# A change to a kernel

A Trainium2 kernel in raw Bass. Each change is traced through the code before it is run; then its result is given, and at the end why.

## The inputs

From the reference program:

~~~python
D_MODEL = 1024
BATCH = 1
SEQ = 1024
DEPTH = 1
DEC_BATCH = 8
DEC_SEQ = 4
PAST_LEN = 8192
PAGE_SIZE = 128
N_META = 16
CONV_CH = D_MODEL // 2
SCONV_K = 3
GDN_HEADS = 4
GDN_DK = 128
GDN_DV = 128
GDN_CONV_K = 4
CHUNK = 64
FFN_HIDDEN = 4 * D_MODEL
EPS = 1e-6
QKV_W = GDN_HEADS * (2 * GDN_DK + GDN_DV)
O_B = 0
O_C = O_B + CONV_CH
O_H = O_C + CONV_CH
O_QKV = O_H + CONV_CH
O_G = O_QKV + QKV_W
O_A = O_G + GDN_HEADS * GDN_DV
O_BETA = O_A + GDN_HEADS
IN_W = O_BETA + GDN_HEADS
MIX_W = CONV_CH + GDN_HEADS * GDN_DV
kernel_name = 'hymba_shortconv_gated_deltanet_step'
_drawn_inputs = setup_inputs
def setup_inputs(seed: int = 0) -> dict:
    key = jax.random.key(seed)
    ks = jax.random.split(key, 20)
    nrm = jax.random.normal
    f32 = jnp.float32
    x_prompt = nrm(ks[0], (BATCH, SEQ, D_MODEL), f32)
    x_sample = nrm(ks[1], (DEC_BATCH, DEC_SEQ, D_MODEL), f32)
    state_conv_a = nrm(ks[2], (DEPTH, DEC_BATCH, SCONV_K - 1, CONV_CH), f32)
    state_conv_qkv = nrm(ks[3], (DEPTH, DEC_BATCH, GDN_CONV_K - 1, QKV_W), f32)
    state_ssm = 0.3 * nrm(ks[4], (DEPTH, DEC_BATCH, GDN_HEADS, GDN_DK, GDN_DV), f32)
    meta_tokens = nrm(ks[5], (N_META, D_MODEL), f32)
    norm_mix = 1.0 + 0.02 * nrm(ks[6], (DEPTH, D_MODEL), f32)
    w_in = nrm(ks[7], (DEPTH, D_MODEL, IN_W), f32) * D_MODEL ** -0.5
    conv_a_w = nrm(ks[8], (DEPTH, SCONV_K, CONV_CH), f32) * SCONV_K ** -0.5
    conv_qkv_w = nrm(ks[9], (DEPTH, GDN_CONV_K, QKV_W), f32) * GDN_CONV_K ** -0.5
    a_log = jnp.log(jax.random.uniform(ks[10], (DEPTH, GDN_HEADS), f32, 1.0, 16.0))
    dt = jnp.exp(jax.random.uniform(ks[11], (DEPTH, GDN_HEADS), f32, np.log(1e-3), np.log(1e-1)))
    dt_bias = dt + jnp.log(-jnp.expm1(-dt))
    gdn_norm = 1.0 + 0.02 * nrm(ks[12], (DEPTH, GDN_DV), f32)
    w_out = nrm(ks[13], (DEPTH, MIX_W, D_MODEL), f32) * MIX_W ** -0.5
    norm_ffn = 1.0 + 0.02 * nrm(ks[14], (DEPTH, D_MODEL), f32)
    w_up = nrm(ks[15], (DEPTH, D_MODEL, FFN_HIDDEN), f32) * D_MODEL ** -0.5
    w_down = nrm(ks[16], (DEPTH, FFN_HIDDEN, D_MODEL), f32) * FFN_HIDDEN ** -0.5
    norm_final = 1.0 + 0.02 * nrm(ks[17], (D_MODEL,), f32)
    return {'x_prompt': x_prompt, 'x_sample': x_sample, 'state_conv_a': state_conv_a,
            'state_conv_qkv': state_conv_qkv, 'state_ssm': state_ssm, 'meta_tokens': meta_tokens,
            'norm_mix': norm_mix, 'w_in': w_in, 'conv_a_w': conv_a_w, 'conv_qkv_w': conv_qkv_w,
            'a_log': a_log, 'dt_bias': dt_bias, 'gdn_norm': gdn_norm, 'w_out': w_out,
            'norm_ffn': norm_ffn, 'w_up': w_up, 'w_down': w_down, 'norm_final': norm_final}
def setup_inputs(seed=0):
    import zlib
    import numpy as np
    out = dict(_drawn_inputs(seed))
    spreads = {}
    factors = {'gdn_norm': 8.0, 'norm_ffn': 3.591, 'norm_final': 2.87}
    for name, (base, spread) in spreads.items():
        noise = np.random.default_rng([zlib.crc32(name.encode()), seed]).standard_normal(out[name].shape)
        drawn = base * np.exp(spread * noise) if base else spread * noise
        out[name] = __import__('jax').numpy.asarray(drawn.astype(out[name].dtype))
    for name, factor in factors.items():
        out[name] = (out[name] * factor).astype(out[name].dtype)
    return out
~~~

## The kernel

This version passes the check below. Parts that the changes do not touch are left out, as marked.

~~~python
from contextlib import ExitStack
import numpy as np
import concourse.bass as bass
from concourse import mybir
ALU = mybir.AluOpType
ACT = mybir.ActivationFunctionType
AX = mybir.AxisListType
F32 = mybir.dt.float32
F32R = mybir.dt.float32r
P = 128
D = 1024
KT = D // P
SEQ, META, NSEQ, LSEQ = 1024, 16, 8, 4
NH = 4
# ... lines 15 to 17 left out
EPS = 1e-6
NS = NSEQ * LSEQ
C0 = NS + META
NT = 1 + SEQ // P
TOK = C0 + SEQ
# ... lines 23 to 28 stand in the diff
O_G = O_QKV + QKVW
O_A = O_G + NH * P
FAR_BELOW = -1e30
SOLVED, SOLVED_SMALL = 32, 16
LEVELS = (5, 6)
# ... lines 34 to 59 left out
def tile_cols(t):
    return (0, C0) if t == 0 else (C0 + (t - 1) * P, P)
def kept_cols(t):
    return (0, NS) if t == 0 else (NS + (t - 1) * P, P)
NG = NH * (NT - 1)
def constants():
    j, i = np.arange(P)[:, None], np.arange(P)[None, :]
    seq = np.where(np.arange(C0) < NS, np.arange(C0) // LSEQ, NSEQ)
    same = seq[:, None] == seq[None, :]
# ... lines 69 to 75 left out
    main[:16, o:o + 2 * NH] = np.tile(np.eye(8), (2, 1))
    row = np.arange(2 * NG)[:, None] % NG
    main[:2 * NG, o + 2 * NH:o + 2 * NH + NT - 1] = np.where(row // NH == np.arange(NT - 1)[None, :], -1, 0)
    main[:2 * NG, o + 2 * NH + NT - 1:] = row % NH == np.arange(NH)[None, :]
# ... lines 80 to 90 left out
def build(nc, x_prompt, x_sample, state_conv_a, state_conv_qkv, state_ssm, meta_tokens, norm_mix, w_in,
# ... lines 92 to 95 left out
    with ctx:
        NY, NSQ = 5, 6
        SLOT = TOK * 4
        R1 = 16512
        RK = R1 + 16 * SLOT
        RYA = RK + 8 * SLOT
# ... lines 102 to 107 left out
        at = {"small": RS}
        def place(name, shape, dt, offset):
            return nc.alloc_sbuf_tensor_at(name, shape, dt, offset=offset)
# ... lines 111 to 118 left out
        def sem(name):
            return ctx.enter_context(nc.semaphore(name))
        ps_pair = [ctx.enter_context(nc.psum_tensor(f"banks{i}", [P, 2, 512], F32)) for i in range(4)]
        ps = [ps_pair[i // 2][:, i % 2, :] for i in range(8)]
        xh = place("xn_high", [P, KT, TOK], F32R, R1)
        xl = place("xn_low", [P, KT, TOK], F32R, R1 + KT * SLOT)
        kf = place("k_feat", [P, NH, TOK], F32, RK)
        vf = place("v_feat", [P, NH, TOK], F32, RK + 16 * SLOT)
        qf = place("q_feat", [P, NH, TOK], F32, RQ)
        ya_h = place("ya_high", [P, NH, TOK], F32R, RYA)
        ya_l = place("ya_low", [P, NH, TOK], F32R, RYA + 4 * SLOT)
        yb_h = place("yb_high", [P, NH, TOK], F32R, RK + 4 * SLOT)
        yb_l = place("yb_low", [P, NH, TOK], F32R, RK)
        hT = place("hT", [P, KT, TOK], F32, RK + 16 * SLOT)
# ... lines 133 to 140 left out
        op_h = [place(f"op_high{i}", [P, 4, HALF], F32R, a) for i, a in enumerate(SLOTS)]
        op_l = [place(f"op_low{i}", [P, 4, HALF], F32R, a + OPB // 2) for i, a in enumerate(SLOTS)]
        op_raw = [place(f"op_raw{i}", [P, 4, HALF], F32, a + OPB // 2) for i, a in enumerate(SLOTS)]
        FIRST_AT = [SLOTS[1 + x // 2] + OPB // 2 * (x % 2) for x in range(NP)]
        op0_h = [place(f"op_first_high{x}", [P, 2, HALF], F32R, a) for x, a in enumerate(FIRST_AT)]
        op0_l = [place(f"op_first_low{x}", [P, 2, HALF], F32R, a + OPB // 4) for x, a in enumerate(FIRST_AT)]
        op0_raw = [place(f"op_first_raw{x}", [P, 2, HALF], F32, a + OPB // 4) for x, a in enumerate(FIRST_AT)]
# ... lines 148 to 153 left out
        x_big = place("x_tok", [P, NT - 1, D], F32, RYA)
        x_small = place("x_tok0", [P, D], F32, RZ)
        square_out = place("square_out", [P, D], F32, RK)
        rows_q = place("rows_q", [28, QKVW], F32, RG)
        rows_a = place("rows_a", [19, CONV], F32, RG + 6144)
        rows_n = place("rows_n", [16, P], F32, RG + 8192)
        ab_raw = place("ab_raw", [P, KT, 8], F32, RG + 3 * SLOT)
# ... lines 161 to 171 stand in the diff
        fold_ab = cm[0:16, 2 * P + 2 * C0:]
        g_picks = place("g_picks", [2 * NG, NT - 1 + NH], F32, RYA + 6 * SLOT + 192)
        tile_pick, head_pick = g_picks[:, 0:NT - 1], g_picks[:, NT - 1:]
        g_pick = place("g_pick", [2 * NG, NT - 1], F32R, RYA + 6 * SLOT + 128)
        g_twice = place("g_twice", [P, 2 * NG], F32, RYA + 6 * SLOT + 256)
        g_high = place("g_high", [2 * NG, P], F32R, RYA + 6 * SLOT + 512)
        g_low = place("g_low", [2 * NG, P], F32R, RYA + 6 * SLOT + 1024)
        g_spread = place("g_spread", [2 * NG, NH * P], F32R, RYA + 7 * SLOT + 1536)
        one = small("one", [P, 1])
# ... lines 181 to 208 left out
        lev = {k: cg[:, P // 2 * i:P // 2 * (i + 1)] for i, k in enumerate(LEVELS)}
# ... lines 210 to 218 left out
        Dm = [place(f"decay{i}", [P, NH * P], F32, RG + a * HB) for i, a in enumerate((0, 1, 4))]
        At_s = [place(f"At_spilled{i}", [P, NH * P], F32, RG + (2 + i) * HB) for i in range(2)]
        gate = [place(f"gate_row{i}", [P, TOK], F32, RG + i * SLOT) for i in range(2)]
        vn = place("vn", [P, NH * P], F32, RG + 2 * SLOT)
        pb = {k: place(f"pairs{k}", [P, NH * P], F32, RG + 2 * SLOT + (2 + i) * HB) for i, k in enumerate(LEVELS)}
        ahead_small = place("ahead_small", [P, C0], F32, RG + 2 * SLOT + 4 * HB)
        assert 4 * HB + 4 * C0 <= 2 * SLOT
        qk0 = place("qk0", [C0, NH * C0], F32, RG + 2 * SLOT + HB)
        RV = RK + 16 * SLOT
# ... lines 228 to 252 left out
        gate_d = scratch("gate_kept_rows", [NH, P, TOK])
        op_d = [scratch(f"ops_kept{b}", [NP, P, n, HALF]) for b, (_, n) in enumerate(BLOCKS)]
# ... lines 255 to 257 left out
        hsq = place("h_squares", [P, TOK], F32, RZ + XS)
        ROW = KEPT * 4
        up_at = (RING, FREE + XS)
        w_up_raw = [place(f"w_up_raw{i}", [P, KT, 2 * P], F32, a) for i, a in enumerate(up_at)]
        s_at = (FREE, FREE + XS + 8192)
        w_up_sum = [place(f"w_up_sum{i}", [P, 4, P], F32, a) for i, a in enumerate(s_at)]
# ... lines 264 to 271 left out
        assert 2 * OPB + 32768 <= 16 * SLOT and s_at[1] + 2048 <= R1
        u_buf = [place(f"u_rows{i}", [P, 2, KEPT], F32, RK + 3 * OPB + 2 * ROW * i) for i in range(2)]
        assert 3 * OPB + 4 * ROW <= 16 * SLOT
# ... lines 275 to 279 left out
        wx_raw = [place(f"w_last_raw{i}", [P, LT, 2 * P], F32, a) for i, a in enumerate(wx_at)]
        wx_l = [place(f"w_last_low{i}", [P, LT, 2 * P], F32R, a) for i, a in enumerate(wx_at)]
# ... lines 282 to 288 left out
        FIN = [t for g in LAST_GROUPS for t in GTILES[g] if t] + [0]
# ... lines 290 to 303 left out
        w_load = [sem("w_load0"), sem("w_load1")]
        w_high = sem("w_high"); w_low = sem("w_low"); acc_done = sem("acc_done")
        acc_read_act = sem("acc_read_act"); acc_read_dve = sem("acc_read_dve")
        z_hist = sem("z_hist"); conv_done = sem("conv_done"); silu_done = sem("silu_done")
        last_cols = sem("last_cols"); last_turned = sem("last_turned"); last_kept = sem("last_kept")
# ... lines 309 to 315 stand in the diff
        g_rows = sem("g_rows"); g_diff = sem("g_diff"); d_exp = sem("d_exp"); kk_made = sem("kk_made"); kk_kept = sem("kk_kept")
        spill_sent = [sem(f"spill_sent{i}") for i in range(5)]; at_sent = [sem("at_sent0"), sem("at_sent1")]
        gathered = sem("gathered"); gathered0 = sem("gathered0"); inverse_set = sem("inverse_set")
        solved = sem("solved"); solved_turned = sem("solved_turned"); solved0 = sem("solved0")
# ... lines 320 to 357 left out
        U_UNIT = {cx: u for u, cx in enumerate(U_SEQ)}
        D_UNIT = {bxp: len(U_SEQ) + u for u, bxp in enumerate(D_SEQ)}
        LAST0 = len(U_SEQ) + len(D_SEQ)
        U_SET = {cx: i for i, cx in enumerate(U_SETS)}
        D_SET = {bxp: len(U_SETS) + i for i, bxp in enumerate(D_SEQ)}
# ... lines 363 to 365 left out
        def unit_tables():
            pairs, reads = [], []
            for u, (c, x) in enumerate(U_SEQ):
# ... lines 369 to 523 left out
        def _(sp):
# ... lines 525 to 553 left out
            def slice_x(f):
# ... lines 555 to 560 left out
                cols, dst = slice(P * f, P * f + P), (xs0, xs)[f % 2]
                sp.dma_start(dst[0:NS, 0, :], xs_v[:, cols]).then_inc(x_slice[f % 2], 16)
                sp.dma_start(dst[:, 1:NT, :], xp_v[:, :, cols]).then_inc(x_slice[f % 2], 16)
# ... lines 564 to 581 left out
            def step(u):
# ... lines 583 to 608 left out
                if u == TILE0["k"]:
                    sp.wait_ge(norms_mid, 2)
# ... lines 611 to 690 left out
            def load_first_op(x):
# ... lines 692 to 694 left out
                sp.dma_start(op0_raw[x][:, :, :], op_d[0][KEPT_OPS.index(PRODUCTS[x][1])]).then_inc(op_load[x // 2 % 2], 16)
# ... lines 696 to 705 left out
            def load_part(b, m):
                k0, n = BLOCKS[b]
                dst = ((w_down_12, w_down_22) if b else (w_first_12, w_first_22))[m]
                sp.wait_ge(w_load[1], (A12_LOADED, A22_LOADED)[m][b] - 16 * n)
                for j in range(n):
                    sp.dma_start(dst[:, j, :, :], w_down_part_v[m, :, k0 + j, :, :]).then_inc(w_load[1], 16)
# ... lines 712 to 781 left out
        def _(pool):
# ... lines 783 to 790 left out
            def split_low(n):
# ... lines 792 to 794 left out
                pool.tensor_tensor(w_l[n % 2][:, :, :], w_raw[n % 2][:, :, :], w_h[n % 2][:, :, :].bitcast(F32),
                                   ALU.subtract).then_inc(w_low, 1)
            for t in range(NT):
                x_power(t)
                if t == 3:
                    pool.wait_ge(ab_hi, 1)
                    pool.tensor_tensor(ab_w[:, :, 8:16], ab_raw[:, :, :], ab_w[:, :, 0:8].bitcast(F32),
                                       ALU.subtract).then_inc(ab_lo, 1)
# ... lines 803 to 851 left out
            def beside():
                pool.wait_ge(norms_mid, 2)
                pool.wait_ge(silu_done, 2 * NH)
                pool.tensor_copy(wq[:, :, :, LSEQ:2 * LSEQ], qf[:, :, 0:NS].rearrange("p h (b r) -> p h b r", r=LSEQ))
                pool.memset(wsT[:, :, NS:C0], 0.0)
                pool.memset(qsT[:, :, NS:C0], 0.0).then_inc(q_beside, 1)
            def decay_states(h):
                pool.wait_ge(sample_made, 1)
# ... lines 860 to 868 stand in the diff
                    history(n)
                if n == 0:
                    pool.wait_ge(x_low, 3 * KT)
                    pick_column()
# ... lines 873 to 897 left out
            def up_sum(c):
                pool.wait_ge(w_load[c % 2], W_UP[c])
                pool.tensor_tensor(up_source(c, "S1"), up_part(c, "A21"), up_part(c, "A22"), ALU.add).then_inc(s_made, 1)
            def up_less_own(c):
                pool.wait_ge(s_made, S_MADE["up", c, "S1"])
                pool.tensor_tensor(up_source(c, "S2"), up_source(c, "S1"), up_part(c, "A11"), ALU.subtract).then_inc(s_made, 1)
            def up_difference(c):
                pool.wait_ge(s_made, S_MADE["up", c, "S1"])
                pool.tensor_tensor(up_part(c, "S3"), up_part(c, "A11"), up_part(c, "A21"), ALU.subtract).then_inc(s_made, 1)
            def up_rest(c):
                pool.wait_ge(s_made, S_MADE["up", c, "S2"])
                pool.tensor_tensor(up_part(c, "S4"), up_part(c, "A12"), up_source(c, "S2"), ALU.subtract).then_inc(s_made, 1)
            def up_low(c, x):
# ... lines 911 to 913 left out
                pool.tensor_tensor(set_l[s % 4][:, :, :], up_source_at(s), set_h[s % 4][:, :, :].bitcast(F32),
                                   ALU.subtract).then_inc(w_low, 1)
            def turned_low(name, j):
                pool.wait_ge(high_s, UP_HIGHS[name][j])
                pool.wait_ge(turned_s, 13 + j)
                pool.tensor_tensor(up_l[name][:, j, :], up_raw[name][:, j, :], up_h[name][:, j, :].bitcast(F32),
                                   ALU.subtract).then_inc(turned_low_s, 1)
# ... lines 921 to 954 left out
            def down_sum(b, pair):
                pool.wait_ge(w_load[0], HALF_LOADED[b])
                pool.wait_ge(w_load[1], A22_LOADED[b])
                pool.tensor_tensor(down_source(b, pair, "S1"), down_source(b, pair, "A21"), down_source(b, pair, "A22"),
                                   ALU.add).then_inc(s_made, 1)
            def down_difference(b, pair):
                pool.wait_ge(s_made, S_MADE[b, pair, "S1"])
                pool.tensor_tensor(down_source(b, pair, "S3"), down_source(b, pair, "A11"), down_source(b, pair, "A21"),
                                   ALU.subtract).then_inc(s_made, 1)
            def down_less_own(b, pair):
                pool.wait_ge(s_made, S_MADE[b, pair, "S1"])
                pool.tensor_tensor(down_source(b, pair, "S2"), down_source(b, pair, "S1"), down_source(b, pair, "A11"),
                                   ALU.subtract).then_inc(s_made, 1)
            def down_rest(b, pair):
                pool.wait_ge(s_made, S_MADE[b, pair, "S2"])
                pool.wait_ge(w_load[1], A12_LOADED[b])
                pool.tensor_tensor(down_source(b, pair, "S4"), down_source(b, pair, "A12"), down_source(b, pair, "S2"),
                                   ALU.subtract).then_inc(s_made, 1)
            def down_low(b, x, pair):
# ... lines 974 to 976 left out
                pool.tensor_tensor(down_set(b, set_l, s), down_source(b, pair, PRODUCTS[x][0]),
                                   down_set(b, set_h, s).bitcast(F32), ALU.subtract).then_inc(w_low, 1)
# ... lines 979 to 1001 left out
            for pair in range(PAIRS):
                pool.wait_ge(w_high, set_made(LAST_SET + pair))
                pool.tensor_tensor(wx_l[pair][:, :, :], wx_raw[pair][:, :, :], wx_h[pair][:, :, :].bitcast(F32),
                                   ALU.subtract).then_inc(w_low, 1)
# ... lines 1006 to 1010 left out
        def _(act):
# ... lines 1012 to 1014 left out
            def split_high(n):
# ... lines 1016 to 1018 left out
                act.activation(w_h[n % 2][:, :, :], w_raw[n % 2][:, :, :], ACT.Copy).then_inc(w_high, 1)
# ... lines 1020 to 1025 left out
            def keep_ab(g):
                c0, w = GROUPS[g]
                act.wait_ge(ab_made, g + 1)
                act.activation(abT[:, c0:c0 + w], ps[7 - g % 2][0:16, 0:w], ACT.Copy).then_inc(ab_kept, 1)
            for t in GTILES[0]:
# ... lines 1031 to 1033 left out
            for m in range(3 * KT):
                g, k = m // KT, m % KT
                c0, w = GROUPS[g]
                act.wait_ge(x_turned, m + 1)
                act.activation(xh[:, k, c0:c0 + w], ps[turn_bank(g, k)][:, 0:w], ACT.Copy,
                               scale=tn[:, k:k + 1]).then_inc(x_high, 1)
                if m == 3:
                    act.wait_ge(s_ahead, 16)
                    act.activation(ab_w[:, :, 0:8], ab_raw[:, :, :], ACT.Copy).then_inc(ab_hi, 1)
# ... lines 1043 to 1056 left out
            def g_exps():
# ... lines 1058 to 1063 left out
                act.activation(sc["egn"][:, :, :], sc["eg"][:, :, :], ACT.Copy, scale=-1.0).then_inc(g_exp, 1)
            def silu(n):
                kind, i, _ = IN_TILES[n]
                dst = {"k": kf, "q": qf, "v": vf}[kind][:, i, :]
                act.wait_ge(conv_done, n + 1)
                act.activation(dst, dst, ACT.Silu).then_inc(silu_done, 1)
            def square(j):
# ... lines 1071 to 1082 stand in the diff
                act.activation(n[:, :, :], n[:, :, :], ACT.Sqrt).then_inc(norms_root, 1)
            def evict(n, g):
                kind, i, _ = IN_TILES[n]
                c0, w = GROUPS[g]
                bank = in_bank(n, g)
                if kind in ("k", "q", "v"):
                    zb = z[n % 2]
                    dst = {"k": kf, "q": qf, "v": vf}[kind][:, i, :]
# ... lines 1091 to 1102 left out
                    if g == 0:
                        act.activation(zb[:, 0:56].rearrange("p (b r) -> p b r", r=7)[:, :, 3:7],
                                       bank[:, 0:NS].rearrange("p (b r) -> p b r", r=LSEQ), ACT.Copy)
                        act.activation(zb[:, 59:59 + w - NS], bank[:, NS:w], ACT.Copy)
                    else:
                        act.activation(zb[:, 59 + c0 - NS:59 + c0 - NS + w], bank[:, 0:w], ACT.Copy)
                    act.activation(dst[:, c0:c0 + w], bank[:, 0:w], ACT.Copy, scale=now).then_inc(acc_read_act, 1)
# ... lines 1110 to 1119 left out
                if kind == "C":
# ... lines 1121 to 1126 left out
                    act.activation(z[0][:, c0:c0 + w], bank[:, 0:w], ACT.Copy).then_inc(acc_read_act, 1)
            def conv_high(n, g):
# ... lines 1129 to 1133 left out
                act.activation(ya_h[:, i, c0:c0 + w], z[1][:, c0:c0 + w], ACT.Copy).then_inc(ya_high_s, 1)
# ... lines 1135 to 1188 left out
            def yb_high(t):
                c0, c = kept_cols(t)
                act.wait_ge(yb_full_s, t + 1)
                act.activation(yb_h[:, :, c0:c0 + c], ybt[:, :, 0:c], ACT.Copy).then_inc(yb_high_s, 1)
# ... lines 1193 to 1255 left out
            def keep_slice(f, g):
# ... lines 1257 to 1261 left out
                act.activation(hT[:, hrow(f), c0:c0 + w], ps[6 + m % 2][:, 0:w], ACT.Copy).then_inc(x_slice_kept, 1)
# ... lines 1263 to 1277 left out
            def turned_high(name, j):
                act.wait_ge(turned_s, 4 * ("T1", "T3", "T2", "T4").index(name) + j + 1)
                act.activation(up_h[name][:, j, :], up_raw[name][:, j, :], ACT.Copy).then_inc(high_s, 1)
            def up_set_high(c, x):
# ... lines 1282 to 1286 left out
                act.activation(set_h[s % 4][:, :, :], up_source(c, name), ACT.Copy).then_inc(w_high, 1)
# ... lines 1288 to 1353 left out
            def down_set_high(b, x, pair):
# ... lines 1355 to 1364 left out
                act.activation(down_set(b, set_h, s), down_source(b, pair, name), ACT.Copy).then_inc(w_high, 1)
            def first_op_high(x):
                act.wait_ge(op_load[x // 2 % 2], FIRST_LOADS[x // 2])
                act.activation(op0_h[x][:, :, :], op0_raw[x][:, :, :], ACT.Copy).then_inc(high_s, 1)
            def op_high(o):
                i = op_slot(o)
                act.wait_ge(op_load[o % 2], op_loads(o))
                act.activation(op_h[i][:, :, :], op_raw[i][:, :, :], ACT.Copy).then_inc(high_s, 1)
            def last_u_high(i):
                act.wait_ge(acc_done, done(D_UNIT[1, 0, PAIRS - 1]))
                act.activation(u_h[:, i, :], u_buf[i // 2][:, i % 2, :], ACT.Copy).then_inc(u_squared, 1)
# ... lines 1376 to 1403 left out
            for pair in range(PAIRS):
                act.activation(wx_h[pair][:, :, :], wx_raw[pair][:, :, :], ACT.Copy).then_inc(w_high, 1)
# ... lines 1406 to 1432 left out
        def _(pe):
# ... lines 1434 to 1445 left out
            pe.transpose(ps[0][:, 0:16], rows_n[:, :], eye[0:16, 0:16]).then_inc(rows_turned, 1)
# ... lines 1447 to 1472 left out
            def made_ab(g):
                w0, w = GROUPS[g]
# ... lines 1475 to 1478 left out
                for k in range(KT):
                    pe.matmul(ps[7 - g % 2][0:16, 0:w], ab_w[:, k, 0:16], xh[:, k, w0:w0 + w], start=(k == 0), stop=False)
                for k in range(KT):
                    ins = pe.matmul(ps[7 - g % 2][0:16, 0:w], ab_w[:, k, 0:16], xl[:, k, w0:w0 + w], start=False,
# ... lines 1483 to 1500 left out
            for f in range(QKVW // P):
                ins = pe.transpose(ps[3][:, 28 * f:28 * f + 28], rows_q[:, P * f:P * f + P], eye[0:28, 0:28])
            for f in range(CONV // P):
                ins = pe.transpose(ps[4][:, 19 * f:19 * f + 19], rows_a[:, P * f:P * f + P], eye[0:19, 0:19])
# ... lines 1505 to 1507 left out
            def turn_last(n, bank):
# ... lines 1509 to 1513 left out
                pe.transpose(ps[bank][0:r, 0:P], last_in[m % 2][:, 0:r], eye).then_inc(last_turned, 1)
            def turn_ab():
                pe.wait_ge(ab_kept, 3)
                for t in range(NT):
                    o, c = tile_cols(t)
                    ins = pe.matmul(ps[5][0:c, 8 * t:8 * t + 8], abT[:, o:o + c], fold_ab, start=True, stop=True)
                ins.then_inc(ab_turned, 1)
            def sum_g():
# ... lines 1522 to 1525 left out
                pe.matmul(ps[5][0:C0, 32:36], upper_s, small_g, start=True, stop=True)
                pe.matmul(ps[5][:, 64:96], one[:, 0:1].to_broadcast([P, P]), big, start=True, stop=True)
                pe.matmul(ps[5][0:C0, 96:100], same_s, small_g, start=True, stop=True)
                pe.matmul(ps[5][:, 128:160], one[0:C0, 0:1].to_broadcast([C0, P]), g_seq[0:C0, :, :],
                          start=True, stop=True).then_inc(g_summed, 1)
            def sum_squares(j):
                if j == 0:
# ... lines 1533 to 1555 stand in the diff
                if t:
                    pe.wait_ge(g_diff, t)
                else:
                    pe.wait_ge(g_ready, 2)
                if t:
                    if t == 1:
                        pe.wait_ge(g_kept, 8)
                    for h in range(0, NH, 2):
                        hs = slice(P * h, P * h + 2 * P)
# ... lines 1565 to 1572 left out
            def turn_g():
                pe.wait_ge(g_kept, 6)
                pe.transpose(ps[5][0:2 * NG, 256:256 + P], g_twice[:, :], eye).then_inc(g_summed, 1)
            def products_kk(t):
                o, c = tile_cols(t)
# ... lines 1578 to 1585 left out
            def products_qk(t, bank):
                o, c = tile_cols(t)
# ... lines 1588 to 1590 left out
            def turn_k(t, bank):
                o, c = tile_cols(t)
                for h in range(NH):
                    ins = pe.transpose(ps[bank][0:c, P * h:P * h + P], kf[:, h, o:o + c], eye)
# ... lines 1595 to 1600 left out
            def state_of_k(t):
                o, c = tile_cols(t)
                pe.wait_ge(xy_kept, len(LEVELS) * t)
                pe.wait_ge(s_kept, t)
                for h in range(NH):
                    hs = slice(P * h, P * h + P)
                    ins = pe.matmul(ps[L_BANK][:, hs], kf[:, h, o:o + c], S[:, hs], start=True, stop=True)
                ins.then_inc(w_made, 1)
            def level_p(t, k):
                m = len(LEVELS) * (t - 1) + LEVELS.index(k)
# ... lines 1611 to 1847 left out
            for g in range(2):
                bank_free(0, g)
                pe.wait_ge(yb_low_s, GTILES[g][-1] + 1)
# ... lines 1851 to 1988 left out
        def _(dve):
# ... lines 1990 to 1994 left out
            def mean_x(t):
                dve.wait_ge(x_sq, t + 1)
                dve.tensor_scalar(ssx[0:rows(t), t:t + 1], ssx[0:rows(t), t:t + 1], 1.0 / D, EPS, ALU.mult,
                                  ALU.add).then_inc(x_ms, 1)
# ... lines 1999 to 2011 left out
            dve.tensor_tensor(w_l[0][:, :, :], w_raw[0][:, :, :], w_h[0][:, :, :].bitcast(F32),
                              ALU.subtract).then_inc(w_low, 1)
            for m in range(3 * KT):
# ... lines 2015 to 2017 left out
                dve.scalar_tensor_tensor(out=xl[:, k, c0:c0 + w], in0=ps[turn_bank(g, k)][:, 0:w], scalar=tn[:, k:k + 1],
                                         in1=xh[:, k, c0:c0 + w].bitcast(F32), op0=ALU.mult,
                                         op1=ALU.subtract).then_inc(x_low, 1)
# ... lines 2021 to 2060 left out
            def ab_first():
# ... lines 2062 to 2066 left out
                link(dve.tensor_tensor(sc["g"][:, :, :], ab[:, :, 0:NH], dtb[:, :].unsqueeze(1).to_broadcast([P, NT, NH]), ALU.add))
                link(dve.tensor_scalar(sc["eg"][:, :, :], sc["g"][:, :, :], -1.0, None, ALU.mult))
                dve.tensor_tensor(sc["eg"][:, :, :], sc["eg"][:, :, :], sc["g"][:, :, :], ALU.max).then_inc(ab_tok, 1)
            def ab_second():
                dve.wait_ge(ab_act, 4)
                link(dve.tensor_scalar(sc["g"][:, :, :], sc["g"][:, :, :], 0.0, None, ALU.max))
                link(dve.tensor_tensor(sc["g"][:, :, :], sc["g"][:, :, :], sc["tmp"][:, :, :], ALU.add))
                link(dve.tensor_tensor(sc["g"][:, :, :], sc["g"][:, :, :], al[:, :].unsqueeze(1).to_broadcast([P, NT, NH]), ALU.mult))
                link(dve.tensor_scalar(sc["g"][:, :, :], sc["g"][:, :, :], -1.0, None, ALU.mult))
                link(dve.tensor_scalar(sc["beta"][:, :, :], sc["beta"][:, :, :], 1.0, None, ALU.add))
# ... lines 2077 to 2080 left out
            def g_keep():
# ... lines 2082 to 2088 left out
                dve.tensor_tensor(sc["egl"][:, 1:NT, :], g3(ps[5][:, 64:96]), sc["gneg"][:, 1:NT, :],
                                  ALU.add).then_inc(g_kept, 1)
                dve.tensor_tensor(sc["egl"][0:C0, 0, :], ps[5][0:C0, 96:100], sc["gneg"][0:C0, 0, :],
                                  ALU.add).then_inc(g_kept, 1)
# ... lines 2093 to 2099 left out
            def spread_g():
                dve.wait_ge(g_summed, 2)
                dve.wait_ge(s_ahead, 64)
                turned = ps[5][0:2 * NG, 256:256 + P]
                dve.tensor_copy(g_pick[:, :], tile_pick)
                link(dve.tensor_copy(g_high[:, :], turned))
                link(dve.tensor_tensor(g_low[:, :], turned, g_high[:, :].bitcast(F32), ALU.subtract))
                for i, part in enumerate((g_high, g_low)):
                    r = slice(NG * i, NG * i + NG)
                    dve.tensor_tensor(h3(g_spread[r, :]), part[r, :].bitcast(F32).unsqueeze(1).to_broadcast([NG, NH, P]),
# ... lines 2110 to 2138 stand in the diff
                link(dve.reciprocal(rk[:, :, :], nk[:, :, :]))
                dve.tensor_tensor(sc["kd_s"][:, :, :], rk[:, :, :], sc["egl"][:, :, :], ALU.mult)
                link(dve.tensor_tensor(c_[:, :, :], rk[:, :, :], sc["beta"][:, :, :], ALU.mult))
                dve.tensor_tensor(p_[:, :, :], c_[:, :, :], rk[:, :, :], ALU.mult).then_inc(norms_done, 1)
                dve.wait_ge(norms_done, 1)
# ... lines 2144 to 2148 left out
            def conv_tap(n, j):
                kind, i, _ = IN_TILES[n]
                f = {"q": 0, "k": NH, "v": 2 * NH}[kind] + i
                dst = {"k": kf, "q": qf, "v": vf}[kind][:, i, :]
# ... lines 2153 to 2155 left out
                tap(z[n % 2], 3, 7, 56, tq[:, f, 24:28], j, 3, dst, begun=True)
# ... lines 2157 to 2161 left out
            def evict_h(n, g):
                i = IN_TILES[n][1]
                c0, w = GROUPS[g]
# ... lines 2165 to 2180 left out
            def evict_b(n, g):
                i = IN_TILES[n][1]
                c0, w = GROUPS[g]
# ... lines 2184 to 2195 left out
            def conv_low(n):
# ... lines 2197 to 2200 left out
                dve.tensor_tensor(ya_l[:, i, 0:KEPT], z[1][:, 0:KEPT], ya_h[:, i, 0:KEPT].bitcast(F32),
                                  ALU.subtract).then_inc(ya_low_s, 1)
# ... lines 2203 to 2228 left out
            def solve_step(tb, inv, tmp, size, j):
                n, m = size - 1 - j, j + 1
                col = tb[:, size * j + j + 1:size * j + size]
                row = inv[:, size * j:size * j + m]
# ... lines 2233 to 2289 left out
            def keep_p(t, k):
# ... lines 2291 to 2296 left out
                dst = pb[k][:, :].rearrange("p (h n two b) -> p h n two b", h=NH, two=2, b=b)[:, :, :, 0, :]
                mask = lev[k].rearrange("p (n b) -> p n b", b=b).unsqueeze(1).to_broadcast([P, NH, P // 2 // b, b])
                dve.tensor_tensor(dst, src, mask, ALU.mult).then_inc(p_kept, 1)
            def keep_xy(t, k):
# ... lines 2301 to 2307 left out
                dve.tensor_tensor(ys, ys, second(made, b), ALU.subtract).then_inc(xy_kept, 1)
# ... lines 2309 to 2328 left out
            def keep_o(t):
# ... lines 2330 to 2334 left out
                dve.tensor_tensor(ob[0:c, :], ps[O_BANK][0:c, :], t1[0:c, :], ALU.add).then_inc(o_kept, 1)
            def norm_o(t):
                c = rows(t)
                dve.wait_ge(o_sq, t + 1)
                dve.tensor_scalar(sc["tmp"][0:c, t, :], sc["sso"][0:c, t, :], 1.0 / P, EPS, ALU.mult,
                                  ALU.add).then_inc(o_ms, 1)
# ... lines 2341 to 2346 left out
            def split_o(t):
                k0, kc = kept_cols(t)
                dve.wait_ge(yb_high_s, t + 1)
                dve.tensor_tensor(yb_l[:, :, k0:k0 + kc], ybt[:, :, 0:kc], yb_h[:, :, k0:k0 + kc].bitcast(F32),
                                  ALU.subtract).then_inc(yb_low_s, 1)
# ... lines 2352 to 2371 left out
            def keep_sample_states(h):
                dve.wait_ge(ss_made, h + 1)
                dve.wait_ge(ss_decayed, h + 1)
                for half, bank in enumerate((O_BANK, S_BANK)):
                    sh = SSs[h // 2][:, h % 2, 4 * half:4 * half + 4, :]
                    dve.tensor_tensor(sh, sh, ps[bank][:, :].rearrange("p (b e) -> p b e", b=4), ALU.add).then_inc(ss_kept, 1)
# ... lines 2378 to 2441 left out
            def split_low(n):
                dve.wait_ge(w_high, n + 1)
                dve.wait_ge(acc_done, 3 * (n - 1))
                dve.tensor_tensor(w_l[n % 2][:, :, :], w_raw[n % 2][:, :, :], w_h[n % 2][:, :, :].bitcast(F32),
                                  ALU.subtract).then_inc(w_low, 1)
            for n in range(N_IN):
                kind, i, _ = IN_TILES[n]
                for g in range(3):
# ... lines 2450 to 2460 left out
                    if u == 7:
                        ab_second()
                    if u == 9:
                        g_keep()
# ... lines 2465 to 2472 stand in the diff
                        keep_norms(0 if u == 17 else 1)
                    if ROWS_AT <= u < ROWS_AT + NT:
                        decay_diff(u - ROWS_AT)
                    if u == 18:
# ... lines 2477 to 2481 left out
                    if u in SMALL_SOLVE:
                        small_solve(SMALL_SOLVE.index(u))
# ... lines 2484 to 2505 left out
            def out_rows(f, g):
# ... lines 2507 to 2512 left out
                dve.tensor_tensor(hc, hc, out_bank(n, g)[:, 0:w], ALU.add).then_inc(acc_read_dve, 1)
# ... lines 2514 to 2517 left out
                else:
                    square = ps[6 + m % 2][:, 0:w]
                    link(dve.tensor_tensor(square, hc, hc, ALU.mult))
                    dve.tensor_tensor(hs_, hs_, square, ALU.add).then_inc(h_sq, 1)
# ... lines 2522 to 2525 left out
            def half_low(name, f, half, count):
                dve.wait_ge(high_s, count)
                dve.scalar_tensor_tensor(out=up_l[name][:, f % 4, :], in0=h_half(f, half), scalar=gain(f),
                                         in1=up_h[name][:, f % 4, :].bitcast(F32), op0=ALU.mult,
                                         op1=ALU.subtract).then_inc(low_s, 1)
            def difference(f):
                dve.tensor_tensor(up_raw["T1"][:, f, :], h_half(f, 0), h_half(f, 1), ALU.subtract).then_inc(turned_s, 1)
            def difference_low(f):
                dve.wait_ge(high_s, 2 * f + 2)
                dve.scalar_tensor_tensor(out=up_l["T1"][:, f, :], in0=up_raw["T1"][:, f, :], scalar=gain(f),
                                         in1=up_h["T1"][:, f, :].bitcast(F32), op0=ALU.mult,
                                         op1=ALU.subtract).then_inc(low_s, 1)
# ... lines 2538 to 2551 left out
            def turned_raw(name, j):
                if name == "T3":
                    dve.wait_ge(high_s, 17 + j)
                    dve.scalar_tensor_tensor(out=up_raw["T3"][:, j, :], in0=h_half(j, 1), scalar=gain(j),
                                             in1=up_raw["T3"][:, j, :], op0=ALU.mult,
                                             op1=ALU.subtract).then_inc(turned_s, 1)
                elif name == "T2":
                    dve.wait_ge(turned_s, 5 + j)
                    dve.scalar_tensor_tensor(out=up_raw["T2"][:, j, :], in0=h_half(j, 0), scalar=gain(j),
                                             in1=up_raw["T3"][:, j, :], op0=ALU.mult,
                                             op1=ALU.subtract).then_inc(turned_s, 1)
                else:
                    dve.wait_ge(turned_s, 9 + j)
                    dve.scalar_tensor_tensor(out=up_raw["T4"][:, j, :], in0=h_half(4 + j, 0), scalar=gain(4 + j),
                                             in1=up_raw["T2"][:, j, :], op0=ALU.mult,
                                             op1=ALU.subtract).then_inc(turned_s, 1)
            def turned_low(name, j):
                dve.wait_ge(high_s, UP_HIGHS[name][j])
                dve.tensor_tensor(up_l[name][:, j, :], up_raw[name][:, j, :], up_h[name][:, j, :].bitcast(F32),
                                  ALU.subtract).then_inc(low_s, 1)
            def mean_h(g):
                c0, w = KEPT_GROUPS[g]
                dve.wait_ge(h_sum, g + 1)
                dve.tensor_scalar(hsq[:, c0:c0 + w], ps[6 + g % 2][:, 0:w], 1.0 / D, EPS, ALU.mult,
                                  ALU.add).then_inc(rstd_mid, 1)
# ... lines 2577 to 2621 left out
            def whole_rows(i):
                u, row = U_UNIT[0, i], i // 4
# ... lines 2624 to 2645 left out
            def turn_u12(c):
                dve.wait_ge(u_squared, 2 * c + 2)
                dve.tensor_tensor(u_half(c, 0, 1), u_half(c, 0, 0), u_half(c, 0, 1), ALU.subtract).then_inc(turned_s, 1)
# ... lines 2649 to 2651 left out
                dve.tensor_tensor(t_tmp["T2"][:, :], u_half(c, 1, 1), u_half(c, 0, 1), ALU.add).then_inc(turned_s, 1)
            def turn_u34(c):
                dve.wait_ge(turned_s, 16 + 4 * c + 2)
                dve.tensor_tensor(t_tmp["T3"][:, :], u_half(c, 0, 0), t_tmp["T2"][:, :], ALU.subtract).then_inc(turned_s, 1)
                dve.tensor_tensor(t_tmp["T4"][:, :], u_half(c, 1, 0), t_tmp["T2"][:, :], ALU.subtract).then_inc(turned_s, 1)
# ... lines 2657 to 2661 left out
            def down_rows(b, x, pair):
# ... lines 2663 to 2665 left out
                for mi, half, sign in (SINGLE_READS[x] if b else (CHAIN_READS[x],)):
                    hc = split(quarter(pair, mi, half))
                    dve.wait_ge(acc_read_dve, read(u - 1))
                    dve.tensor_tensor(hc, hc, both, ALU.add if sign > 0 else ALU.subtract).then_inc(acc_read_dve, 1)
            def first_op_low(x):
                dve.wait_ge(high_s, FIRST_HIGH + x + 1)
                dve.tensor_tensor(op0_l[x][:, :, :], op0_raw[x][:, :, :], op0_h[x][:, :, :].bitcast(F32),
                                  ALU.subtract).then_inc(low_s, 1)
            def op_low(o, part):
                i, rows_ = op_slot(o), slice(2 * part, 2 * part + 2)
                dve.wait_ge(high_s, FIRST_HIGH + NP + o + 1)
                dve.tensor_tensor(op_l[i][:, rows_, :], op_raw[i][:, rows_, :], op_h[i][:, rows_, :].bitcast(F32),
                                  ALU.subtract).then_inc(low_s, 1)
            def last_u_low(i):
                dve.wait_ge(u_squared, 2 * UP_PAIRS + i + 1)
                dve.tensor_tensor(u_l[:, i, :], u_buf[i // 2][:, i % 2, :], u_h[:, i, :].bitcast(F32), ALU.subtract).then_inc(u_scaled, 1)
# ... lines 2682 to 2775 left out
            def last_rows(q):
# ... lines 2777 to 2783 left out
                dve.tensor_tensor(hc, hc, unit_bank(u)[:, 0:w], ALU.add).then_inc(acc_read_dve, 1)
            def mean_square(r):
# ... lines 2786 to 2789 left out
                dve.tensor_scalar(ssx[0:c, t:t + 1], ssx[0:c, t:t + 1], 1.0 / D, EPS, ALU.mult, ALU.add).then_inc(x_ms, 1)
# ... lines 2791 to 2843 left out
~~~

## The check

Each version is built for the chip and then run in the instruction-level simulator with its race detector on. The run must end, and the outputs must be finite and agree with the reference within bounds. A version can fail by a data race, a semaphore race, a deadlock, NaN or inf, wrong values, a read of memory that it has not written, or a refusal by the build. The simulator fills memory that was never written with NaN and refuses most reads of bytes that still belong to an earlier tile.

## Change 1, to the kernel above

~~~diff
--- before.py
+++ after.py
@@ -23,6 +23,9 @@
 PRM = TOK - NS
 GROUPS = [(0, C0 + 2 * P), (C0 + 2 * P, 3 * P), (C0 + 5 * P, 3 * P)]
 GTILES = [(0, 1, 2), (3, 4, 5), (6, 7, 8)]
+QUAD = 32
+QUARTERS = [(0, C0 + 2 * P), (C0 + 2 * P, 2 * P), (C0 + 4 * P, 2 * P), (C0 + 6 * P, 2 * P)]
+QTILES = [(0, 1, 2), (3, 4), (5, 6), (7, 8)]
 KEPT = NS + SEQ
 KEPT_GROUPS = [(0, NS + 2 * P), (NS + 2 * P, 3 * P), (NS + 5 * P, 3 * P)]
 O_B, O_C, O_H, O_QKV = 0, CONV, 2 * CONV, 3 * CONV
@@ -161,11 +164,8 @@
         ab_w = place("ab_w", [P, KT, 16], F32R, RG + 3 * SLOT + 256)
         abT = place("abT", [16, TOK], F32, RK + 4 * SLOT)
         sq = [place(f"squares{i}", [P, TOK], F32, RYA + i * SLOT) for i in range(2)]
-        sq_h = [place(f"squares_high{i}", [P, TOK], F32R, RYA + (2 + i) * SLOT) for i in range(2)]
-        sq_l = [place(f"squares_low{i}", [P, TOK], F32R, RYA + (4 + i) * SLOT) for i in range(2)]
-        NROW = 3 * NH
-        pick = place("pick", [P, 2 * NROW], F32R, RYA + 6 * SLOT)
-        ssr = place("ss_rows", [NROW, 3 * P], F32, RYA + 7 * SLOT)
+        pick = place("pick", [P, 2 * QUAD], F32, RYA + 2 * SLOT)
+        ssr = place("ss_rows", [P, QUARTERS[0][1]], F32, RYA + 3 * SLOT)
         cm = small("c_main", [P, 2 * P + 2 * C0 + 2 * NH])
         eye, upper = cm[:, 0:P], cm[:, P:2 * P]
         upper_s, same_s = cm[0:C0, 2 * P:2 * P + C0], cm[0:C0, 2 * P + C0:2 * P + 2 * C0]
@@ -309,7 +309,7 @@
         last_sent = [sem("last_sent0"), sem("last_sent1")]
         ya_high_s = sem("ya_high_s")
         ya_low_s = sem("ya_low_s")
-        sq_full = sem("sq_full"); sq_high = sem("sq_high"); sq_low = sem("sq_low"); pick_set = sem("pick_set")
+        sq_full = sem("sq_full"); pick_set = sem("pick_set")
         ss_rows = sem("ss_rows"); ss_turned = sem("ss_turned"); ss_done = sem("ss_done")
         norms_mid = sem("norms_mid"); norms_root = sem("norms_root"); norms_done = sem("norms_done")
         s_levels = sem("s_levels"); s_ahead = sem("s_ahead"); s_states = sem("s_states")
@@ -860,9 +860,9 @@
                 sh = SSs[h // 2][:, h % 2, :, :]
                 pool.tensor_tensor(sh, sh, eg_seq[:, :, h:h + 1].to_broadcast([P, NSEQ, P]), ALU.mult).then_inc(ss_decayed, 1)
             def pick_column():
-                pool.memset(pick[:, :].bitcast(F32), 0.0).then_inc(pick_set, 1)
+                pool.memset(pick[:, :], 0.0).then_inc(pick_set, 1)
                 pool.wait_ge(pick_set, 1)
-                pool.memset(pick[:, NROW:NROW + 1].bitcast(F32), 1.0).then_inc(pick_set, 1)
+                pool.memset(pick[:, QUAD:QUAD + 1], 1.0).then_inc(pick_set, 1)
             for n in range(N_IN):
                 kind, i, _ = IN_TILES[n]
                 if kind in ("k", "q", "v"):
@@ -1071,12 +1071,8 @@
                 src = (kf if j < NH else qf)[:, j % NH, :]
                 act.wait_ge(silu_done, j + 1)
                 if j >= 2:
-                    act.wait_ge(sq_low, j - 1)
+                    act.wait_ge(ss_done, j - 1)
                 act.activation(sq[j % 2][:, :], src, ACT.Square).then_inc(sq_full, 1)
-                act.wait_ge(sq_full, j + 1)
-                if j >= 2:
-                    act.wait_ge(ss_done, j - 1)
-                act.activation(sq_h[j % 2][:, :], sq[j % 2][:, :], ACT.Copy).then_inc(sq_high, 1)
             def norm_roots(i):
                 n = sc[("nk", "rq_s")[i]]
                 act.wait_ge(norms_mid, i + 1)
@@ -1533,23 +1529,20 @@
                     pe.wait_ge(pick_set, 2)
                 if j == NH:
                     pe.wait_ge(norms_mid, 1)
-                pe.wait_ge(sq_low, j + 1)
+                pe.wait_ge(sq_full, j + 1)
                 i = j % NH
-                for m, g in enumerate((1, 0, 2)):
-                    c0, w = GROUPS[g]
-                    row = NH * g + i
-                    for part in (sq_h, sq_l):
-                        ins = pe.matmul(ps[7][0:NROW, 0:w], pick[:, NROW - row:2 * NROW - row], part[j % 2][:, c0:c0 + w],
-                                        start=(i == 0 and m == 0 and part is sq_h),
-                                        stop=(i == NH - 1 and m == 2 and part is sq_l))
+                for a, (c0, w) in enumerate(QUARTERS):
+                    ins = pe.matmul(ps[7][QUAD * a:QUAD * a + QUAD, 0:w], pick[:, QUAD - i:2 * QUAD - i],
+                                    sq[j % 2][:, c0:c0 + w], start=(i == 0), stop=(i == NH - 1))
                 ins.then_inc(ss_done, 1)
             def turn_squares(i):
                 pe.wait_ge(ss_rows, i + 1)
-                for t in range(NT):
-                    o, c = tile_cols(t)
-                    g = [t in x for x in GTILES].index(True)
-                    o -= GROUPS[g][0]
-                    ins = pe.transpose(ps[7][0:c, NROW * t:NROW * t + NROW], ssr[:, o:o + c], eye[0:NROW, 0:NROW])
+                for a, ts in enumerate(QTILES):
+                    r = slice(QUAD * a, QUAD * a + NH)
+                    for t in ts:
+                        o, c = tile_cols(t)
+                        o -= QUARTERS[a][0]
+                        ins = pe.transpose(ps[7][0:c, NH * t:NH * t + NH], ssr[r, o:o + c], eye[r, r])
                 ins.then_inc(ss_turned, 1)
             def decay_rows(t):
                 c = rows(t)
@@ -2110,29 +2103,19 @@
                                       head_pick[r, :].unsqueeze(2).to_broadcast([NG, NH, P]), ALU.mult)\
                        .then_inc(g_kept, 1)
             nk, rk, c_, p_ = sc["nk"], sc["rk"], sc["c"], sc["p"]
-            def square_low(j):
-                dve.wait_ge(sq_high, j + 1)
-                if j >= 2:
-                    dve.wait_ge(ss_done, j - 1)
-                dve.tensor_tensor(sq_l[j % 2][:, :], sq[j % 2][:, :], sq_h[j % 2][:, :].bitcast(F32),
-                                  ALU.subtract).then_inc(sq_low, 1)
             def keep_rows(i):
                 dve.wait_ge(ss_done, NH * (i + 1))
                 dve.wait_ge(ss_turned, i)
-                dve.tensor_copy(ssr[:, :], ps[7][0:NROW, 0:3 * P]).then_inc(ss_rows, 1)
+                w0, w = QUARTERS[0][1], QUARTERS[1][1]
+                dve.tensor_copy(ssr[0:QUAD, w:w0], ps[7][0:QUAD, w:w0])
+                dve.tensor_copy(ssr[:, 0:w], ps[7][:, 0:w]).then_inc(ss_rows, 1)
             def keep_norms(i):
                 dst = (nk, sc["rq_s"])[i]
                 dve.wait_ge(ss_turned, i + 1)
                 link(dve.memset(dst[:, 0, :], 1.0))
-                for g, ts in enumerate(GTILES):
-                    turned = ps[7][:, 0:NROW * NT].rearrange("p (t r) -> p t r", r=NROW)
-                    r0 = NH * g
-                    if g == 0:
-                        dve.tensor_scalar(dst[0:C0, 0, :], turned[0:C0, 0, r0:r0 + NH], EPS, None, ALU.add)
-                        ts = ts[1:]
-                    ins = dve.tensor_scalar(dst[:, ts[0]:ts[-1] + 1, :], turned[:, ts[0]:ts[-1] + 1, r0:r0 + NH],
-                                            EPS, None, ALU.add)
-                ins.then_inc(norms_mid, 1)
+                turned = ps[7][:, 0:NH * NT].rearrange("p (t h) -> p t h", h=NH)
+                dve.tensor_scalar(dst[0:C0, 0, :], turned[0:C0, 0, :], EPS, None, ALU.add)
+                dve.tensor_scalar(dst[:, 1:NT, :], turned[:, 1:NT, :], EPS, None, ALU.add).then_inc(norms_mid, 1)
             def scale_norms_k():
                 dve.wait_ge(norms_root, 1)
                 dve.wait_ge(g_exp, 4)
@@ -2465,8 +2448,6 @@
                         double_g()
                     if u == 12:
                         spread_g()
-                    if u % 3 == 0 and 6 <= u < 6 + 6 * NH:
-                        square_low((u - 6) // 3)
                     if u in (16, 28):
                         keep_rows(0 if u == 16 else 1)
                     if u in (17, 29):
~~~

### Trace

1. The hunks, in order:
   - Constants: `QUAD=32`, `QUARTERS`, `QTILES`.
   - SBUF: `sq_h` and `sq_l` go. `pick` becomes F32 [128,64] at RYA+2·SLOT. `ssr` becomes F32 [128,304] at RYA+3·SLOT.
   - Semaphores `sq_high` and `sq_low` go.
   - `pick_column` (Pool) memsets the new pick.
   - `square` (ACT) drops its Copy, and its reuse wait becomes `ss_done`.
   - `sum_squares` (PE) writes four quadrants of `ps[7]`.
   - `turn_squares` transposes from partition bases 0, 32, 64 and 96.
   - `square_low` (DVE) goes, together with its call.
   - `keep_rows` makes two copies.
   - `keep_norms` reads a 4-wide layout.

2. Groups. C0 = 32+16 = 48. QUARTERS = (0,304), (304,256), (560,256), (816,256), and the last ends at 1072 = TOK. The tile starts are 0, 48, 176, 304, 432, 560, 688, 816, 944. QTILES (0,1,2), (3,4), (5,6), (7,8) matches: tile 3 starts at 304, tile 5 at 560, tile 7 at 816. The widest write is 304·4 = 1216 bytes, inside one 2 KiB bank.

3. Space. SLOT = 1072·4 = 4288. `sq` covers RYA to +2·SLOT. `pick` takes 256 bytes from +2·SLOT and `ssr` 1216 bytes from +3·SLOT. `g_picks`, `g_pick`, `g_high` and `g_spread` all start beyond +6·SLOT, so neither new place meets them. Both lie in ranges that `sq_h` held before.

4. Does `pick` overwrite live x data? `x_big` spans 32768 bytes from RYA, which covers RYA+2·SLOT. `pool.wait_ge(x_low, 3 * KT)` precedes `pick_column()`. x_low of 24 means that the last turned x tile was consumed, so the PE reads of `x_big` are over. The second memset waits for `pick_set` 1, and PE waits for 2. `ssr` is written only after ss_done 4, which follows from pick_set 2, so it is ordered too.

5. Selection column. `pick[:, 32-i:64-i]` holds the one at index 32, hence output row i. At i=0 it is columns 32:64, with the one at row 0. At i=2 it is 30:62, row 2. At i=3 it is 29:61, row 3. All 64 columns were set before by the memset. Both operands are plain F32, as in other fp32 matmuls of the kernel such as `kf` by `S`, so no float32r rounding rule applies. Precision is not below that of the old split.

6. Does each `start=(i == 0)` erase another group? The Trainium skill's PSUM page puts the cleared region at the bank times the written quadrants. Outputs 0:32, 32:64, 64:96 and 96:128 occupy one quadrant each. j=0 clears each quadrant once; j=1, 2 and 3 add over the same columns. At j=4 the starts clear the bits that the transposes left. The groups are independent.

7. May PE overwrite bank 7 at j=4? `pe.wait_ge(norms_mid, 1)` follows both reads of `keep_norms(0)`. At j=0 the four matmuls now touch 128 partitions, where 12 rows were touched before. Earlier full-height readers of the turn banks ended with x_low 24, which is carried through pick_set 2. The bank's ab reader, `keep_ab`, uses rows 0:16, and the old 12 rows already overlapped it. Placement lines for other users of bank 7 are left out.

8. `square(j)`. j=0 and j=1 do not wait. j=2 waits for ss_done 1, after PE read `sq[0]` for j=0. j=7 waits for ss_done 6, after j=5 read `sq[1]`. That increment sits on the last of four matmuls, and the TensorE page states that matmuls complete in program order. The reuse is closed by the same number that guarded `sq_h`.

9. Can the shorter chain deadlock? Old ACT waited for `sq_low` j-1, its own sq_full and ss_done j-1; new ACT waits for ss_done alone. PE exchanges sq_low j+1 for sq_full j+1, which is produced earlier. DVE loses waits only. `keep_rows(0)` needs ss_done 4 at u=16 and `keep_norms(0)` comes at u=17; PE at j=4 needs norms_mid 1. No new edge arises, so no cycle is added.

10. `keep_rows`. w0=304, w=256. The first copy takes rows 0:32, columns 256:304, and the second takes all rows, columns 0:256. Is any byte unwritten? Quadrant 0 was written 0:304 and the others 0:256, each with all 32 rows, zeros included. The increment is only on the second copy. The PSUM page calls VectorE a strict FIFO and both copies are engine instructions, so the second one's completion covers the first. The second call waits for ss_turned 1 before reusing `ssr`.

11. `turn_squares`. For tile 2, o = 176 and the columns are 176:304 of rows 0:4. For tile 5, o = 0 and rows are 64:68. For tile 8, o = 944-816 = 128, columns 128:256 of rows 96:100. `eye[r, r]` gives a 4×4 identity on the same partitions. Bases 0/32/64/96 are the legal ones in the TensorE page. Outputs are columns 4t:4t+4, up to 36.

12. Do those transposes conflict in the bank? Tiles 2 and 3 use row tiles 0 and 32, and both write all quadrants of bank 7 with four fp32 columns and no semaphore between them. The PSUM page cited in step 6 says that different row tiles writing one bank at once may collide. So this is a real hazard on silicon, met at 2→3, 4→5 and 6→7. The bytes are disjoint and both come from one engine in queue order. Whether the check treats two TensorE writes as a bank conflict is not shown by any printed line, so it stays the open risk.

13. `keep_norms`. The memset of slot 0 is linked before the 48-row overwrite. Rows 0:48 of columns 0:4 and all rows of 4:36 were written. The last op increments norms_mid once per call, giving 1 and 2 as ACT expects. The order h inside t matches the row i = head.

14. Later reuse. `ya_h` rows 2 and 3 now cover `pick` and `ssr`. Their last PE reads precede ss_turned 2, then norms_mid 2, which `norm_roots(1)` waits for on ACT, the engine that writes `ya_h`. The exact call point on ACT is left out, yet `keep_norms(1)` stands at u=29, before the conv tiles if the twelve q/k/v tiles come first.

15. Weighing. Arithmetic, bits, slots and semaphores all close. The riskiest new access is the row-tile change between transposes into `ps[7]`. On the printed lines, what orders it is PE's single queue with in-order matmul completion, over disjoint columns. A bank conflict is the only serious alternative. The forecast is a pass, with reserve for that conflict.

Verdict before the run: it passes the check (chance of passing: 66 in 100).

### Result

The version failed with a data race.

~~~text
PsumBankConflict: PSUM bank conflict (core 0): PE WRITE(banks3) and the earlier PE WRITE(banks3) both use PSUM bank 7, partitions 0-31, and nothing orders them: the earlier instruction is PE instruction #610 and engine PE is only synchronized with PE instructions through #583. PSUM collision: two Tensor Engine matmuls from different row tiles (stationary operands at SBUF partitions 0 and 32, tiling mode 32x128) write the same PSUM bank quadrant (partitions 0-127 and 0-127) without ordering. The PE array runs different row tiles of one tiling mode concurrently; on trn2 this is NRT error 1004 (PSUM_COLLISION) at 4 or more fp32 columns per matmul and silently wrong sums at 1-2 columns.
Prior Instruction I-4601 :  PE Matmult out=[dt.float32@banks3_set+520:[[1024, 128], [1, 4]]] in=[dt.float32@c_main_142_set:[[360, 4], [1, 4]], dt.float32@ss_rows_141_set+176:[[304, 4], [1, 128]]] start_tensor_calc=True stop_tensor_calc=True is_transpose=True tile_size=(32, 128) tile_position=(0, 0) 
Current Instruction I-4602 :  PE Matmult out=[dt.float32@banks3_set+524:[[1024, 128], [1, 4]]] in=[dt.float32@c_main_142_set+11552:[[360, 4], [1, 4]], dt.float32@ss_rows_141_set+9728:[[304, 4], [1, 128]]] start_tensor_calc=True stop_tensor_calc=True is_transpose=True tile_size=(32, 128) tile_position=(32, 0) 
~~~

## Trying a fix

Step 12 found it: I-4601 is tile 2's transpose (`ss_rows` offset 176, position (0, 0)) and I-4602 tile 3's (offset 9728 = 32·304, position (32, 0)), both into bank 7. Each change of `a` in `turn_squares` must wait for the previous row tile's completion.

~~~diff
--- before.py
+++ after.py
@@ -311,5 +311,5 @@
         ya_low_s = sem("ya_low_s")
         sq_full = sem("sq_full"); pick_set = sem("pick_set")
-        ss_rows = sem("ss_rows"); ss_turned = sem("ss_turned"); ss_done = sem("ss_done")
+        ss_rows = sem("ss_rows"); ss_turned = sem("ss_turned"); ss_done = sem("ss_done"); ss_part = sem("ss_part")
         norms_mid = sem("norms_mid"); norms_root = sem("norms_root"); norms_done = sem("norms_done")
         s_levels = sem("s_levels"); s_ahead = sem("s_ahead"); s_states = sem("s_states")
@@ -1539,4 +1539,7 @@
                 pe.wait_ge(ss_rows, i + 1)
                 for a, ts in enumerate(QTILES):
+                    if a:
+                        ins.then_inc(ss_part, 1)
+                        pe.wait_ge(ss_part, (len(QTILES) - 1) * i + a)
                     r = slice(QUAD * a, QUAD * a + NH)
                     for t in ts:
~~~

The last transpose of row tiles 0, 32 and 64 raises `ss_part`, and PE waits for 1, 2, 3 in call 0 and 4, 5, 6 in call 1, so all three changes per call are ordered. `ss_turned` still rises once per call. One semaphore is added where the change removed two. Each wait follows its own increment, so no deadlock arises. The remaining risk is a left-out later user of the moved `pick` and `ssr` bytes. A pass is likely. Chance of passing: 88 in 100.

The patched version passed the check.

The run confirms that waiting at each change of row tile within a call ends the conflict; the patched version was not run on a chip. The patch cures the fault: each `pe.wait_ge(ss_part, ...)` holds PE until the previous row tile's last transpose has completed. It gives up the overlap of row tiles 0, 32, 64 and 96, and keeps every part of the change. The other TensorE instructions of the change, the matmuls of `sum_squares`, take operands over all 128 partitions and need no such wait.

## Why change 1 failed

The rule that decides the case stands in the Trainium skill's PSUM page: two TensorE writes from different row tiles of one tiling mode into one bank × quadrant collide, even on disjoint columns. PE queue order does not prevent this. Before the change, `ssr[:, o:o + c]` held 12 rows and was paired with `eye[0:NROW, 0:NROW]`, so every transpose started at partition 0 and used one row tile.

A run of the failing version on trn2 would be exposed to the same fault: each output has 4 fp32 columns, where both the page and the message give error 1004.

The trace in hindsight. Step 12 found the hazard and recalled the row-tile rule, then left it open because "Whether the check treats two TensorE writes as a bank conflict is not shown". Step 15 then let "PE's single queue with in-order matmul completion, over disjoint columns" order the writes. The PSUM page contradicts that: it reports the error for TensorE against TensorE from different row tiles, at 4 or more fp32 columns, and `NH * t:NH * t + NH` is exactly 4 wide. The check's description names a race detector and does not mention bank conflicts, which gave no ground to discount the rule.

Step 11 called bases 0/32/64/96 legal, which is true of each instruction alone and says nothing of the pair. Step 6 was right to pass `sum_squares`: its four outputs lie in different quadrants, and its operands span all rows. The patched version leaves those matmuls as they were.

To carry over. When a change makes matmuls or transposes of one tiling mode read from different 32-partition bases, check whether their outputs share a PSUM bank and quadrant without a semaphore between them; disjoint columns and PE queue order do not make that safe.
